# A change to a kernel

A Trainium2 kernel in raw Bass. Each change is traced through the code before it is run; then its result is given, and at the end why.

## The inputs

From the reference program:

~~~python
D_MODEL = 1024
BATCH = 1
SEQ = 256
DEPTH = 2
N_MIXERS = 3
Q_BLOCK = 128
ROPE_THETA = 500000.0
EPS = 1e-6
MAX_POS_OFFSET = 4096
SB_HEADS = 8
SB_HEAD_DIM = D_MODEL // SB_HEADS
MLA_HEADS = 8
MLA_Q_LORA = 256
MLA_KV_LORA = 128
MLA_NOPE_DIM = 128
MLA_ROPE_DIM = 64
MLA_V_DIM = D_MODEL // MLA_HEADS
DSA_HEADS = 8
DSA_KV_HEADS = 2
DSA_HEAD_DIM = 128
DSA_ROT_DIM = DSA_HEAD_DIM // 4
IDX_HEADS = 8
IDX_DIM = 64
IDX_ROT_DIM = IDX_DIM // 4
DSA_TOPK_MAX = 256
DSA_IN_WIDTH = (DSA_HEADS * DSA_HEAD_DIM + 2 * DSA_KV_HEADS * DSA_HEAD_DIM
                + IDX_HEADS * IDX_DIM + IDX_DIM + IDX_HEADS)
D_FF = 2816
N_EXPERTS = 8
TOP_K = 2
D_FF_EXPERT = 1408
kernel_name = 'hybrid_sb_mla_dsa_moe_adaln'
_drawn_inputs = setup_inputs
def setup_inputs(seed: int = 0) -> dict:
    key = jax.random.key(seed)
    keys = iter(jax.random.split(key, 40))
    def nrm(shape, scale):
        return jax.random.normal(next(keys), shape, jnp.float32) * scale
    def gain(shape):
        return 1.0 + nrm(shape, 0.02)
    d = D_MODEL
    n_a, n_b, n_c = _n_layers_of(N_MIXERS, 0), _n_layers_of(N_MIXERS, 1), _n_layers_of(N_MIXERS, 2)
    n_dense, n_moe = _n_layers_of(2, 0), _n_layers_of(2, 1)
    x = nrm((BATCH, SEQ, d), 1.0)
    c = nrm((BATCH, d), 1.0)
    offset = jax.random.randint(next(keys), (BATCH, 1), 0, MAX_POS_OFFSET, dtype=jnp.int32)
    positions = offset + jnp.arange(SEQ, dtype=jnp.int32)[None, :]
    return {
        'x': x,
        'c': c,
        'positions': positions,
        'ada_w': nrm((DEPTH, d, 6 * d), 0.5 * d ** -0.5),
        'ada_b': nrm((DEPTH, 6 * d), 0.02),
        'norm_g': gain((DEPTH, 4, d)),
        'sb_w_in': nrm((n_a, d, 3 * SB_HEADS * SB_HEAD_DIM), d ** -0.5),
        'sb_w_out': nrm((n_a, SB_HEADS * SB_HEAD_DIM, d), (SB_HEADS * SB_HEAD_DIM) ** -0.5),
        'mla_w_in': nrm((n_b, d, MLA_Q_LORA + MLA_KV_LORA + MLA_ROPE_DIM), d ** -0.5),
        'mla_g_q': gain((n_b, MLA_Q_LORA)),
        'mla_w_q_up': nrm((n_b, MLA_Q_LORA, MLA_HEADS * (MLA_NOPE_DIM + MLA_ROPE_DIM)), MLA_Q_LORA ** -0.5),
        'mla_g_kv': gain((n_b, MLA_KV_LORA)),
        'mla_w_kv_up': nrm((n_b, MLA_KV_LORA, MLA_HEADS * (MLA_NOPE_DIM + MLA_V_DIM)), MLA_KV_LORA ** -0.5),
        'mla_w_out': nrm((n_b, MLA_HEADS * MLA_V_DIM, d), (MLA_HEADS * MLA_V_DIM) ** -0.5),
        'dsa_w_in': nrm((n_c, d, DSA_IN_WIDTH), d ** -0.5),
        'dsa_g_kidx': gain((n_c, IDX_DIM)),
        'dsa_w_out': nrm((n_c, DSA_HEADS * DSA_HEAD_DIM, d), (DSA_HEADS * DSA_HEAD_DIM) ** -0.5),
        'ffn_w_gu': nrm((n_dense, d, 2 * D_FF), d ** -0.5),
        'ffn_w_down': nrm((n_dense, D_FF, d), D_FF ** -0.5),
        'moe_w_router': nrm((n_moe, d, N_EXPERTS), d ** -0.5),
        'moe_b_router': nrm((n_moe, N_EXPERTS), 0.01),
        'moe_w_gu': nrm((n_moe, N_EXPERTS, d, 2 * D_FF_EXPERT), d ** -0.5),
        'moe_w_down': nrm((n_moe, N_EXPERTS, D_FF_EXPERT, d), D_FF_EXPERT ** -0.5),
    }
def setup_inputs(seed=0):
    import zlib
    import numpy as np
    out = dict(_drawn_inputs(seed))
    spreads = {}
    factors = {'mla_g_q': 5.632, 'mla_g_kv': 3.383, 'moe_b_router': 3.139}
    for name, (base, spread) in spreads.items():
        noise = np.random.default_rng([zlib.crc32(name.encode()), seed]).standard_normal(out[name].shape)
        drawn = base * np.exp(spread * noise) if base else spread * noise
        out[name] = __import__('jax').numpy.asarray(drawn.astype(out[name].dtype))
    for name, factor in factors.items():
        out[name] = (out[name] * factor).astype(out[name].dtype)
    return out
~~~

## The kernel

This version passes the check below. Parts that the changes do not touch are left out, as marked.

~~~python
from contextlib import ExitStack
import concourse.bass as bass
from concourse import mybir
F32 = mybir.dt.float32
F32R = mybir.dt.float32r
I32 = mybir.dt.int32
ALU = mybir.AluOpType
ACT = mybir.ActivationFunctionType
AX = mybir.AxisListType
P = 128
T = 256
TC = T // P
D = 1024
DC = D // P
# ... lines 15 to 20 left out
QL, KVL, NOPE, ROPE = 256, 128, 128, 64
HR = ROPE // 2
MLA_IN = QL + KVL + ROPE
QW = NOPE + ROPE
KVW = 2 * P
E = 8
# ... lines 27 to 35 left out
NEG = -1.0e30
# ... lines 37 to 42 left out
NROWS = 21
def trunk(nc, x_d, c_d, pos_d, ada_w, ada_b, norm_g, sb_w_in, sb_w_out, mla_w_in, mla_g_q, mla_w_q_up,
# ... lines 45 to 108 left out
    with ctx:
        cursor = [(nc.sbuf_base + 63) // 32 * 32]
        def sb(name, shape, dt=F32, at=None):
            if at is None:
                at = cursor[0]
                cursor[0] += (4 * piece_elems(shape[1:]) + 31) // 32 * 32
            return nc.alloc_sbuf_tensor_at(name, shape, dt, offset=at)
# ... lines 116 to 120 left out
        xhat = sb("xhat", [P, TC, D])
        hT_at = cursor[0]
        hT_hi = sb("hT_hi", [P, DC, T], F32R)
        hT_lo = sb("hT_lo", [P, DC, T], F32R)
        gate = [sb(f"gate{w}", [P, D]) for w in range(2)]
        rows = sb("rows", [NROWS, D])
        ident = sb("ident", [P, P])
        ones = sb("ones", [P, P])
        neg_ge = sb("neg_ge", [P, P])
        neg_one = sb("neg_one", [P, P])
        before = sb("before", [P, P])
        causal = sb("causal", [P, P])
        cols = sb("cols", [P, DC, NROWS])
        lat_rows = sb("lat_rows", [3, P])
        lat_g = sb("lat_g", [P, 3])
        cond = sb("cond", [P, DC])
        shift = sb("shift", [P, 4, DC])
        scale = sb("scale", [P, 4, DC])
# ... lines 139 to 141 left out
        freq = sb("freq", [1, HR])
        pos_i = sb("pos_i", [P, TC], I32)
        pos_f = sb("pos_f", [P, TC])
        ang = sb("ang", [P, 2, TC, HR])
# ... lines 146 to 166 stand in the diff
        chosen = sb("chosen", [P, 2, TC, E])
        row_f = sb("row_f", [P, 2, TC])
        blank = sb("blank", [P, D])
        row_in = sb("row_in", [P, 2 * TC], I32)
        row_out = sb("row_out", [P, 2 * TC], I32)
        count_f = sb("count_f", [P, 1])
        n_last = sb("n_last", [P, 1], I32)
        acc_at = cursor[0]
        acc = sb("acc", [P, 6 * D])
        base = cursor[0]
        t32 = sb("t32", [P, DC, T], at=base + 36864)
        junk = sb("junk", [P, D], at=base)
        v0 = sb("v0", [P, TC, D], at=base)
        qkT = sb("qkT", [P, SB_H, 2 * T], at=base + 8192)
        stick = [sb(f"stick{g}", [P, 4, 3, P], at=base + 24576 + 6144 * g) for g in range(2)]
        gT_hi = sb("gT_hi", [P, FC, T], F32R, at=base)
        gT_lo = sb("gT_lo", [P, FC, T], F32R, at=base + 22528)
        hid = [sb(f"hid{b}", [P, 2, T], at=xhat_at + 2048 * b) for b in range(2)]
        qn = sb("qn", [P, TC, MLA_H * QW], at=base)
        kvn = sb("kvn", [P, TC, MLA_H * KVW], at=base + 12288)
        lat = sb("lat", [P, TC, QL + KVL], at=base + 28672)
        kr = sb("kr", [P, TC, ROPE], at=base + 31744)
        cT = sb("cT", [P, 3, T], at=base + 32256)
        cT_hi = sb("cT_hi", [P, 3, T], F32R, at=base + 35328)
        cT_lo = sb("cT_lo", [P, 3, T], F32R, at=base + 38400)
        krT = sb("krT", [ROPE, T], at=base + 41472)
        rt = sb("rt", [P, 4, MLA_H, HR], at=xhat_at)
        prob0 = sb("prob0", [P, 4, 3, P], at=base + 35328)
        prob1 = sb("prob1", [P, 4, 3, P], at=base + 28672)
        prob = [prob0, prob1]
        qnT = sb("qnT", [P, MLA_H, T], at=hT_at)
        knT = sb("knT", [P, MLA_H, T], at=hT_at + 8192)
        qrT = sb("qrT", [ROPE, MLA_H, T], at=acc_at)
        nmax = sb("nmax", [P, 2, TC, 4], at=base + 42496)
        psum_p = sb("psum_p", [P, 2, TC, 4], at=base + 42560)
        rsum = sb("rsum", [P, 2, TC, 4], at=base + 42624)
        xe_in = sb("xe_in", [P, D], at=base)
        ysb = sb("ysb", [P, D], at=base + 4096)
        xe32 = sb("xe32", [P, DC, P], at=base + 8192)
        xe_hi = sb("xe_hi", [P, DC, P], F32R, at=base + 12288)
        xe_lo = sb("xe_lo", [P, DC, P], F32R, at=base + 16384)
        eT_hi = sb("eT_hi", [P, EFC, P], F32R, at=base + 20480)
# ... lines 209 to 215 stand in the diff
        NB = 3
        m_hi = w_hi + [sb("m_hi2", [P, PIECE], F32R, at=acc_at + 8192)]
        m_lo = w_lo + [sb("m_lo2", [P, PIECE], F32R, at=acc_at + 16384)]
        x_rows = nc.dram_tensor("x_rows", [(VISITS + 1) * P, D], F32, kind="Internal").ap()
        y_rows = nc.dram_tensor("y_rows", [(VISITS + 1) * P, D], F32, kind="Internal").ap()
        assert base + 45056 <= nc.sbuf_usable_end, (base, nc.sbuf_usable_end)
        ps = ctx.enter_context(nc.psum_tensor("ps", [P, 8, 512], F32))
        def sem(name):
            return ctx.enter_context(nc.semaphore(name))
        landed = [sem(f"landed{r}") for r in range(R)]
        s_x, s_rows, s_small, s_out = sem("s_x"), sem("s_rows"), sem("s_small"), sem("s_out")
# ... lines 227 to 229 left out
        consts, idn = sem("consts"), sem("idn")
# ... lines 231 to 236 left out
        mod_mm, mod_ok = sem("mod_mm"), sem("mod_ok")
# ... lines 238 to 241 left out
        xhat_done = sem("xhat_done")
        tr_done = sem("tr_done")
        t_done, hThi, hTlo = sem("t_done"), sem("hThi"), sem("hTlo")
# ... lines 245 to 252 left out
        lat_ok, lat_T, cT_ok, cThi, cTlo = sem("lat_ok"), sem("lat_T"), sem("cT_ok"), sem("cThi"), sem("cTlo")
        ev_q, ev_kv, rope_ok = sem("ev_q"), sem("ev_kv"), sem("rope_ok")
        qT_mm, qT_ok, kT_mm, kT_ok = sem("qT_mm"), sem("qT_ok"), sem("kT_mm"), sem("kT_ok")
# ... lines 256 to 267 stand in the diff
                                              sem("e_glo"))
        e_y, e_blank = sem("e_y"), sem("e_blank")
        filled, total = [], [0] * R
# ... lines 271 to 285 left out
        def chain(eng, step_sem):
            count = [0]
            def link(ins):
                ins.then_inc(step_sem, 1)
                count[0] += 1
                eng.wait_ge(step_sem, count[0])
            return link
        block = ctx.enter_context(nc.Block())
        @block.sync
        def _(sp):
# ... lines 296 to 302 left out
            sp.wait_ge(consts, 7)
            for rows_d in (x_rows, y_rows):
                sp.dma_start(rows_d.rearrange("(p v) n -> p v n", p=P),
                             blank[:, :].unsqueeze(1).broadcast_to([P, VISITS + 1, D])).then_inc(s_blank, 16)
# ... lines 307 to 318 left out
        def _(pool):
            pool.memset(ones[:, :], 1.0).then_inc(consts, 1)
            pool.memset(neg_one[:, :], -1.0).then_inc(consts, 1)
            pool.memset(blank[:, :], 0.0).then_inc(consts, 1)
            pool.memset(causal[:, :], 0.0).then_inc(consts, 1)
# ... lines 324 to 331 stand in the diff
            pool.affine_select(out=neg_ge[:, :], in_=neg_one[:, :], compare_op=ALU.is_ge, fill=0.0, base=0,
                               pattern=[[-1, P]], channel_multiplier=1).then_inc(consts, 1)
            pool.affine_select(out=before[:, :], in_=ones[:, :], compare_op=ALU.is_gt, fill=0.0, base=0,
# ... lines 335 to 340 stand in the diff
                    for b in (0, 2):
                        pool.affine_select(out=stick[g][:, :, b, :], in_=stick[g][:, :, b, :], compare_op=ALU.is_gt,
                                           fill=0.0, base=0, pattern=[[0, 4], [1, P]], channel_multiplier=-1)\
# ... lines 344 to 346 left out
            for r in range(2):
                for c in range(TC):
                    n = TC * r + c
                    pool.indirect_dma_start(x_rows, bass.IndirectOffsetOnAxis(ap=row_in[:, n:n + 1], axis=0),
                                            xhat[:, c, :], None).then_inc(s_rows_x, 16)
# ... lines 352 to 374 left out
        def _(act):
            link = chain(act, act_step)
            act.dma_start(x[:, :, :], x_d[0].rearrange("(c p) n -> p c n", p=P)).then_inc(s_x, 16)
            act.dma_start(lat_rows[0:2, :], mla_g_q[0].rearrange("(k n) -> k n", n=P)).then_inc(s_lat, 16)
            act.dma_start(lat_rows[2:3, :], mla_g_kv).then_inc(s_lat, 16)
            act.dma_start(freq[:, :], inv_freq).then_inc(s_lat, 16)
# ... lines 381 to 388 stand in the diff
                if m >= 2:
                    act.wait_ge(used, m - 1)
                cols_n = piece_elems(stream[n][3])
                act.activation(w_hi[m % 2][:, 0:cols_n], ring[n % R][:, 0:cols_n], ACT.Copy).then_inc(hi_done, 1)
# ... lines 393 to 419 left out
            def modulated_hi(v):
                for b in range(4):
                    act.wait_ge(t_done, 4 * v + b + 1)
                    act.activation(hT_hi[:, 2 * b:2 * b + 2, :], t32[:, 2 * b:2 * b + 2, :], ACT.Copy)\
                        .then_inc(hThi, 1)
            def gain(n, w, b0):
                act.wait_ge(gate_mm, n + 1)
                act.activation(gate[w][:, :].rearrange("p (a b) -> p a b", a=2), ps[:, b0:b0 + 2, :],
                               ACT.Copy).then_inc(gain_ok, 1)
            def head_hi(g, n):
                act.wait_ge(pv_mm, n + 1)
                act.activation(hT_hi[:, 4 * g:4 * g + 4, :], ps[:, 4 * g:4 * g + 4, 0:T], ACT.Copy).then_inc(oT_hi, 1)
            act.wait_ge(consts, 1)
            warm(ACT.Silu)
            act.wait_ge(cols_ok, 1)
            act.activation(cond[:, :], cols[:, :, COND_ROW], ACT.Silu).then_inc(cond_ok, 1)
# ... lines 436 to 454 left out
            for g in range(6):
# ... lines 456 to 459 left out
                for b in range(2):
                    if g < 4:
                        s, h = g // 2, 4 * (g % 2) + 2 * b
                        act.activation(qkT[:, h:h + 2, s * T:(s + 1) * T],
                                       ps[:, 2 * g + b, :].rearrange("p (a t) -> p a t", a=2), ACT.Copy,
                                       scale=(float(P) ** -0.5 if s == 0 else 1.0)).then_inc(ev_qkv, 1)
# ... lines 466 to 491 left out
            def g_hi(j):
                act.wait_ge(hid_ok, j + 1)
                act.activation(gT_hi[:, 2 * j:2 * j + 2, :], hid[j % 2][:, :, :], ACT.Copy).then_inc(gThi, 1)
# ... lines 495 to 527 left out
            act.activation(cT_hi[:, :, :], cT[:, :, :], ACT.Copy).then_inc(cThi, 1)
            hi(M + 4)
            for u in range(2):
                act.wait_ge(used, M + 3 + u)
                for c in range(TC):
                    for s in range(2):
                        act.activation(qn[:, c, u * 768 + s * 384:u * 768 + (s + 1) * 384],
                                       ps[:, 4 * (1 - u) + 2 * c + s, 0:384], ACT.Copy,
                                       scale=float(QW) ** -0.5).then_inc(ev_q, 1)
            act.wait_ge(used, M + 5)
            for c in (1, 0):
                for s in range(4):
                    act.activation(kvn[:, c, s * 512:(s + 1) * 512], ps[:, 4 * c + s, :], ACT.Copy).then_inc(ev_kv, 1)
            act.wait_ge(qT_mm, 1)
            act.activation(qnT[:, :, :].rearrange("p (b a) t -> p b (a t)", b=4), ps[:, 4:8, :], ACT.Copy)\
                .then_inc(qT_ok, 1)
            act.wait_ge(rT_mm, 1)
            act.activation(qrT[:, :, :].rearrange("p (b a) t -> p b (a t)", b=4), ps[0:ROPE, 4:8, :], ACT.Copy)\
# ... lines 546 to 555 left out
                                   accum_out=psum_p[:, g, 1, h:h + 1]).then_inc(exp_ok, 1)
            for g in range(2):
                head_hi(g, 2 + g)
            for k in range(2, 4):
# ... lines 560 to 567 stand in the diff
                n_c = piece_elems(expert_piece(0, k % NK)[1])
                act.activation(m_hi[k % NB][:, 0:n_c], ring[(N0 + k) % R][:, 0:n_c], ACT.Copy).then_inc(hi_done, 1)
            ehi(0, 0)
            ehi(0, 1)
            warm(ACT.Exp)
            act.wait_ge(lg_mm, 1)
            act.wait_ge(wt_a, 1)
            act.activation(wt[:, 1, :], diff[:, :], ACT.Exp).then_inc(wt_ok, 1)
# ... lines 576 to 578 left out
            def x_half(n, b):
                act.wait_ge(e_xT, n + b + 1)
                for a in range(4):
                    k = 4 * b + a
                    ins = act.activation(xe32[:, k, :], ps[:, 1 + 2 * b, a * P:(a + 1) * P], ACT.Identity,
                                         scale=scale[:, 3, k:k + 1], bias=shift[:, 3, k:k + 1])
                ins.then_inc(e_t, 1)
                act.wait_ge(e_t, n + b + 1)
                act.activation(xe_hi[:, 4 * b:4 * b + 4, :], xe32[:, 4 * b:4 * b + 4, :], ACT.Copy).then_inc(e_xhi, 1)
            def y_out(n):
                act.wait_ge(used, n)
                act.activation(ysb[:, :].rearrange("p (a b) -> p a b", a=2), ps[:, 6:8, :], ACT.Copy).then_inc(e_y, 1)
# ... lines 591 to 595 left out
            def visit_hi(i, more):
# ... lines 597 to 601 left out
                def eg_hi(j):
                    act.wait_ge(e_hidT, EG * i + j + 1)
                    act.activation(eT_hi[:, f0[j]:f0[j] + EW[j], :].rearrange("p a b -> p (a b)"),
                                   ps[:, 2 * j, 0:gw[j]], ACT.Copy).then_inc(e_ghi, 1)
# ... lines 606 to 640 left out
        def _(dve):
            link = chain(dve, dve_step)
            pieces = [0]
            def lo(m):
# ... lines 645 to 649 left out
                dve.tensor_tensor(w_lo[m % 2][:, 0:cols_n], ring[n % R][:, 0:cols_n],
                                  w_hi[m % 2][:, 0:cols_n].bitcast(F32), ALU.subtract).then_inc(freed, 1)
            def ada(count):
                for _ in range(count):
# ... lines 654 to 659 left out
                    if k == 0:
                        dve.tensor_scalar(dst, ring[n % R][:, :], cond[:, 0:1], None, ALU.mult).then_inc(freed, 1)
                    else:
                        dve.wait_ge(freed, n)
                        dve.scalar_tensor_tensor(dst, ring[n % R][:, :], cond[:, k:k + 1], dst, ALU.mult,
                                                 ALU.add).then_inc(freed, 1)
            def mean_square(u, c, width):
                dve.wait_ge(ss_done, TC * u + c + 1)
                dve.tensor_scalar(ssq[:, u, c:c + 1], ssq[:, u, c:c + 1], 1.0 / width, EPS, ALU.mult, ALU.add)\
# ... lines 669 to 676 left out
            def normalise(u):
                if u == 0:
                    dve.wait_ge(s_x, 16)
                for c in range(TC):
                    rms(u, c, D)
                    dve.tensor_scalar(xhat[:, c, :], x[:, c, :], rstd[:, u, c:c + 1], None, ALU.mult)\
                        .then_inc(xhat_done, 1)
            def modulated(v, between=()):
                def cut(b):
                    dve.wait_ge(hThi, 4 * v + b + 1)
                    dve.tensor_tensor(hT_lo[:, 2 * b:2 * b + 2, :], t32[:, 2 * b:2 * b + 2, :],
                                      hT_hi[:, 2 * b:2 * b + 2, :].bitcast(F32), ALU.subtract).then_inc(hTlo, 1)
                for b in range(4):
                    dve.wait_ge(tr_done, 4 * v + b + 1)
                    for a in range(2):
                        k = 2 * b + a
                        ins = dve.tensor_scalar(t32[:, k, :], ps[:, b, a * T:(a + 1) * T], scale[:, v, k:k + 1],
                                                shift[:, v, k:k + 1], ALU.mult, ALU.add)
                    ins.then_inc(t_done, 1)
# ... lines 696 to 706 stand in the diff
            def gate_rows(n, w, b0):
                dve.wait_ge(gain_ok, n + 1)
                dve.wait_ge(gate_mm, n + 1)
                g = gate[w][:, :].rearrange("p (a b) -> p a b", a=2)
                dve.tensor_tensor(g, ps[:, b0:b0 + 2, :], g, ALU.mult).then_inc(gate_ok, 1)
            def residual(q, u, srcs, w):
                for c in range(TC):
                    rms(u, c, D)
                    dst, g = xhat[:, c, :], gate[w][:, :]
                    if len(srcs[c].shape) == 3:
                        dst, g = (a.rearrange("p (a b) -> p a b", a=2) for a in (dst, g))
                    link(dve.scalar_tensor_tensor(dst, srcs[c], rstd[:, u, c:c + 1], g, ALU.mult, ALU.mult))
                    dve.tensor_tensor(x[:, c, :], x[:, c, :], xhat[:, c, :], ALU.add).then_inc(x_done, 1)
                dve.wait_ge(x_done, TC * (q + 1))
            def head_lo(g, n):
                dve.wait_ge(oT_hi, n + 1)
                dve.tensor_tensor(hT_lo[:, 4 * g:4 * g + 4, :], ps[:, 4 * g:4 * g + 4, 0:T],
                                  hT_hi[:, 4 * g:4 * g + 4, :].bitcast(F32), ALU.subtract).then_inc(oT_lo, 1)
            dve.wait_ge(rowsT, 1)
            dve.tensor_copy(cols[:, :, :], ps[:, 5, 0:DC * NROWS].rearrange("p (k r) -> p k r", k=DC)).then_inc(cols_ok, 1)
# ... lines 727 to 729 left out
            ada(DC - 2)
            lo(0)
            mod_cols(0, 4)
            modulated(0)
# ... lines 734 to 739 left out
            dve.wait_ge(s_small, 48)
# ... lines 741 to 788 left out
            def g_lo(j):
                dve.wait_ge(gThi, j + 1)
                dve.tensor_tensor(gT_lo[:, 2 * j:2 * j + 2, :], hid[j % 2][:, :, :],
                                  gT_hi[:, 2 * j:2 * j + 2, :].bitcast(F32), ALU.subtract).then_inc(gTlo, 1)
            for j in range(FG):
# ... lines 794 to 800 left out
                dve.tensor_tensor(hid[j % 2][:, :, :], hid[j % 2][:, :, :],
                                  ps[:, 2 * (j % 2) + 1, :].rearrange("p (a t) -> p a t", a=2), ALU.mult)\
# ... lines 803 to 814 left out
            lo(M)
            residual(1, 3, [ps[:, 0:2, :], ps[:, 2:4, :]], 1)
            normalise(4)
# ... lines 818 to 823 stand in the diff
                for u, c, width in latents:
                    part(u, c, width)
            dve.wait_ge(rstd_done, TC * 7)
            for c in range(TC):
                dve.tensor_scalar(lat[:, c, 0:QL], ps[:, c, 0:QL], rstd[:, 5, c:c + 1], None, ALU.mult)
                dve.tensor_scalar(lat[:, c, QL:QL + KVL], ps[:, c, QL:QL + KVL], rstd[:, 6, c:c + 1], None, ALU.mult)
                ins = dve.tensor_copy(kr[:, c, :], ps[:, c, QL + KVL:MLA_IN])
            ins.then_inc(lat_ok, 1)
            gate_rows(2, 0, 4)
            lo(M + 3)
            dve.wait_ge(lat_T, 1)
            for k in range(3):
# ... lines 836 to 843 stand in the diff
            def rotate(x1, x2, cos, sin, t):
                dve.tensor_tensor(t[0], x1, cos, ALU.mult)
                dve.tensor_tensor(t[1], x2, sin, ALU.mult)
                dve.tensor_tensor(t[2], x2, cos, ALU.mult)
                link(dve.tensor_tensor(t[3], x1, sin, ALU.mult))
                dve.tensor_tensor(x1, t[0], t[1], ALU.subtract)
                return dve.tensor_tensor(x2, t[2], t[3], ALU.add)
            for c in range(TC):
                link(rotate(kr[:, c, 0:HR], kr[:, c, HR:ROPE], trig[:, 0, c, :], trig[:, 1, c, :],
                            [rt[:, n, 0, :] for n in range(4)]))
            dve.wait_ge(ev_q, 8)
            for c in range(TC):
                q = qn[:, c, :].rearrange("p (h w) -> p h w", h=MLA_H)
                cos, sin = (trig[:, s, c, :].unsqueeze(1).broadcast_to([P, MLA_H, HR]) for s in range(2))
                ins = rotate(q[:, :, NOPE:NOPE + HR], q[:, :, NOPE + HR:QW], cos, sin, [rt[:, n, :, :] for n in range(4)])
                if c + 1 < TC:
                    link(ins)
# ... lines 861 to 864 left out
            dve.tensor_copy(krT[:, :], ps[0:ROPE, 0, 0:T]).then_inc(rT_d, 1)
# ... lines 866 to 868 left out
            for g in range(2):
# ... lines 870 to 872 left out
                link(dve.tensor_tensor(prob[g][:, :, 0, :], sc[:, :, 0, :],
                                       causal[:, :].unsqueeze(1).broadcast_to([P, 4, P]), ALU.add))
                link(dve.tensor_tensor(prob[g][:, :, 2, :], sc[:, :, 2, :],
                                       causal[:, :].unsqueeze(1).broadcast_to([P, 4, P]), ALU.add))
                dve.tensor_reduce(nmax[:, g, 0, :], prob[g][:, :, 0, :], AX.X, ALU.max, negate=True)
                dve.tensor_reduce(nmax[:, g, 1, :], prob[g][:, :, 1:3, :].rearrange("p h b n -> p h (b n)"), AX.X,
                                  ALU.max, negate=True).then_inc(smax_ok, 1)
            for g in range(2):
                dve.wait_ge(exp_ok, 8 * (g + 1))
                link(dve.reciprocal(rsum[:, g, :, :], psum_p[:, g, :, :]))
                dve.tensor_tensor(prob[g][:, :, 0, :], prob[g][:, :, 0, :],
                                  rsum[:, g, 0, :].unsqueeze(2).broadcast_to([P, 4, P]), ALU.mult)
                late = prob[g][:, :, 1:3, :].rearrange("p h b n -> p h (b n)")
                dve.tensor_tensor(late, late, rsum[:, g, 1, :].unsqueeze(2).broadcast_to([P, 4, 2 * P]),
                                  ALU.mult).then_inc(prob_ok, 1)
# ... lines 888 to 891 left out
            for g in range(2):
                head_lo(g, 2 + g)
            lo(M + 2)
# ... lines 895 to 904 stand in the diff
                dve.tensor_tensor(m_lo[k % NB][:, 0:n_c], ring[(N0 + k) % R][:, 0:n_c],
# ... lines 906 to 944 stand in the diff
            link(dve.tensor_scalar(wt[:, 0, :], wt[:, 1, :], 1.0, None, ALU.add))
            link(dve.reciprocal(wt[:, 0, :], wt[:, 0, :]))
            link(dve.tensor_tensor(wt[:, 1, :], wt[:, 1, :], wt[:, 0, :], ALU.mult))
            def x_lo(n, b):
                dve.wait_ge(e_xhi, n + b + 1)
                dve.tensor_tensor(xe_lo[:, 4 * b:4 * b + 4, :], xe32[:, 4 * b:4 * b + 4, :],
                                  xe_hi[:, 4 * b:4 * b + 4, :].bitcast(F32), ALU.subtract).then_inc(e_xlo, 1)
# ... lines 952 to 958 left out
            def visit_lo(i, more):
                def times_up(j):
                    dve.wait_ge(e_sil, EG * i + j + 1)
                    dve.tensor_tensor(ehid[j % 2][:, 0:gw[j]], esil[j % 2][:, 0:gw[j]], ps[:, 2 * j + 1, 0:gw[j]],
                                      ALU.mult).then_inc(e_hid, 1)
                def eg_lo(j):
# ... lines 965 to 967 left out
                    dve.tensor_tensor(out, ps[:, 2 * j, 0:gw[j]], hi, ALU.subtract).then_inc(e_glo, 1)
# ... lines 969 to 990 left out
            for c in range(TC):
                dve.wait_ge(s_yof, 64)
                link(dve.tensor_scalar(macc[:, c, :], y_of[:, 0, c, :], wt[:, 0, c:c + 1], None, ALU.mult))
                dve.scalar_tensor_tensor(macc[:, c, :], y_of[:, 1, c, :], wt[:, 1, c:c + 1], macc[:, c, :], ALU.mult,
                                         ALU.add).then_inc(comb_ok, 1)
# ... lines 996 to 999 left out
        def _(pe):
# ... lines 1001 to 1020 left out
            def product_T(m, k0, b0, begin, end):
# ... lines 1022 to 1024 left out
                for f in range(4):
                    o = ps[:, b0 + f // 2, (f % 2) * T:(f % 2 + 1) * T]
                    for k in range(4):
                        w_h, w_l = bh[:, k, f * P:(f + 1) * P], bl[:, k, f * P:(f + 1) * P]
                        pe.matmul(o, w_h, hT_lo[:, k0 + k, :], start=(begin and k == 0 and f % 2 == 0), stop=False,
                                  skip_group_check=True)
                        pe.matmul(o, w_h, hT_hi[:, k0 + k, :], start=False, stop=False, skip_group_check=True)
                        ins = pe.matmul(o, w_l, hT_hi[:, k0 + k, :], start=False,
                                        stop=(end and k == 3 and f % 2 == 1), skip_group_check=True)
                ins.then_inc(used, 1)
            def transpose_xhat(v):
                for c in range(TC):
                    pe.wait_ge(xhat_done, TC * v + c + 1)
                    for b in range(4):
                        for a in range(2):
                            k = 2 * b + a
                            ins = pe.transpose(ps[:, b, a * T + c * P:a * T + (c + 1) * P],
# ... lines 1042 to 1052 stand in the diff
            def gate_spread(l, w, b0):
                s = 3 * w + 2
                for a in range(2):
                    pe.matmul(ps[:, b0 + a, :], ones[:, :], acc[:, s * D + a * 512:s * D + (a + 1) * 512],
                              start=True, stop=False)
                    pe.matmul(ps[:, b0 + a, :], ident[0:NROWS, 6 * l + s:6 * l + s + 1].to_broadcast([NROWS, P]),
                              rows[0:NROWS, a * 512:(a + 1) * 512], start=False, stop=True)
                for a in range(2):
                    r = 12 + 4 * l + 2 * w + 1
                    ins = pe.matmul(ps[:, b0 + 2 + a, :], ident[0:NROWS, r:r + 1].to_broadcast([NROWS, P]),
                                    rows[0:NROWS, a * 512:(a + 1) * 512], start=True, stop=True)
                ins.then_inc(gate_mm, 1)
            def ada_ready(l, thirds):
                pe.wait_ge(freed, ada_no[(l, thirds, DC - 1)] + 1)
            def bank(base_, step):
                return lambda c: ps[:, base_ + step * c, :]
            pe.wait_ge(idn, 1)
            pe.wait_ge(consts, 10)
            pe.wait_ge(s_rows, 16 * 3)
            for k in range(DC):
                ins = pe.transpose(ps[:, 5, k * NROWS:(k + 1) * NROWS], rows[0:NROWS, k * P:(k + 1) * P],
                                   ident[0:NROWS, 0:NROWS])
            ins.then_inc(rowsT, 1)
            transpose_xhat(0)
            def keep_clock(n):
                for _ in range(n):
                    pe.matmul(ps[:, 7, 0:P], ones[:, :], ones[:, :], start=True, stop=True)
            for k in range(3, DC):
# ... lines 1081 to 1085 left out
            for g in range(4):
                for h in range(2):
                    if g == 0:
                        pe.wait_ge(hTlo, 2 * h + 2)
                    if g == 2:
                        pe.wait_ge(mod_ok, 1)
                    product_T(2 * g + h, 4 * h, 2 * g, h == 0, h == 1)
                if g == 0:
                    pe.wait_ge(s_lat, 48)
                    pe.matmul(ps[:, 6, 0:HR], ones[0:1, :], freq[0:1, :], start=True, stop=True)
                    pe.transpose(ps[:, 6, HR:HR + 3], lat_rows[0:3, :], ident[0:3, 0:3]).then_inc(freqT, 1)
# ... lines 1097 to 1139 left out
            product(M + 1, 4, [(0, 512, bank(5, 2))], hT_hi, hT_lo, True, False)
# ... lines 1141 to 1143 left out
            product(M + 2, 0, [(0, 512, bank(4, 2))], hT_hi, hT_lo, False, True)
            ada_ready(0, 1)
            gate_spread(0, 0, 0)
            product(M + 3, 0, [(0, 512, bank(5, 2))], hT_hi, hT_lo, False, True, True)
            ada_ready(0, 2)
            pe.wait_ge(gate_ok, 1)
            mod_columns(1, 0)
            pe.wait_ge(mod_ok, 2)
# ... lines 1152 to 1154 left out
            for j in range(FG):
                if j >= 2:
                    pe.wait_ge(hid_ok, j - 1)
                for h in range(2):
                    if j == 0:
                        pe.wait_ge(hTlo, 6 + 2 * h)
# ... lines 1161 to 1163 left out
            halves = [(0, 512, bank(0, 2)), (512, 512, bank(1, 2))]
            for d in range(FG):
                pe.wait_ge(gTlo, d + 1)
                product(M + d, 2 * d, halves, gT_hi, gT_lo, d == 0, d == FG - 1, d == FG - 1)
# ... lines 1168 to 1179 stand in the diff
                for c in range(TC):
# ... lines 1181 to 1189 stand in the diff
            n = no_of[M + 4]
            pe.wait_ge(freed, n + 1)
            for c in range(TC):
                for s in range(4):
# ... lines 1194 to 1198 left out
            for h in range(MLA_H):
                for c in range(TC):
                    ins = pe.transpose(ps[:, 4 + h // 2, (h % 2) * T + c * P:(h % 2) * T + (c + 1) * P],
                                       qn[:, c, h * QW:h * QW + NOPE], ident[:, :])
            ins.then_inc(qT_mm, 1)
            pe.wait_ge(ev_kv, 8)
            for h in range(MLA_H):
                for c in range(TC):
                    ins = pe.transpose(ps[:, h // 2, (h % 2) * T + c * P:(h % 2) * T + (c + 1) * P],
                                       kvn[:, c, h * KVW:h * KVW + NOPE], ident[:, :])
# ... lines 1209 to 1211 left out
            for h in range(MLA_H):
                for c in range(TC):
                    ins = pe.transpose(ps[0:ROPE, 4 + h // 2, (h % 2) * T + c * P:(h % 2) * T + (c + 1) * P],
                                       qn[:, c, h * QW + NOPE:(h + 1) * QW], ident[:, :])
            ins.then_inc(rT_mm, 1)
            pe.wait_ge(kT_ok, 1)
            for c in range(TC):
                ins = pe.transpose(ps[0:ROPE, 0, c * P:(c + 1) * P], kr[:, c, :], ident[:, :])
# ... lines 1220 to 1222 left out
            for g in range(2):
                for h in range(4 * g, 4 * g + 4):
                    for q0, o, keys in ((0, ps[:, h, 0:P], P), (P, ps[:, h, P:3 * P], T)):
# ... lines 1226 to 1228 left out
            for g in range(2):
                pe.wait_ge(prob_ok, g + 1)
                for h in range(4):
                    for b in range(3):
                        ins = pe.transpose(ps[:, 4 * g + h, b * P:(b + 1) * P], prob[g][:, h, b, :], ident[:, :])
# ... lines 1234 to 1236 left out
                weighted_values(g, prob, lambda c, h: kvn[:, c, h * KVW + NOPE:(h + 1) * KVW])
            pe.wait_ge(oT_lo, 4)
            M = first["mla_out"]
# ... lines 1240 to 1268 stand in the diff
            def turn_x(n, b):
                for a in range(4):
                    k = 4 * b + a
                    ins = pe.transpose(ps[:, 1 + 2 * b, a * P:(a + 1) * P], xe_in[:, k * P:(k + 1) * P], ident[:, :])
# ... lines 1273 to 1383 left out
~~~

## The check

Each version is built for the chip and then run in the instruction-level simulator with its race detector on. The run must end, and the outputs must be finite and agree with the reference within bounds. A version can fail by a data race, a semaphore race, a deadlock, NaN or inf, wrong values, a read of memory that it has not written, or a refusal by the build. The simulator fills memory that was never written with NaN and refuses most reads of bytes that still belong to an earlier tile.

## Change 1, to the kernel above

~~~diff
--- before.py
+++ after.py
@@ -146,21 +146,21 @@
         turns = sb("turns", [P, 2, TC, HR])
         trig = sb("trig", [P, 2, TC, HR])
         wr = sb("wr", [P, DC, E])
-        wr_hi = sb("wr_hi", [P, DC, E], F32R)
-        wr_lo = sb("wr_lo", [P, DC, E], F32R)
-        br = sb("br", [E, 1])
+        wr_mod = sb("wr_mod", [P, DC, E])
+        br = sb("br", [1, E])
+        lg_add = sb("lg_add", [P, E])
+        ones_r = sb("ones_r", [P, P], F32R)
+        before_r = sb("before_r", [P, P], F32R)
         lg = sb("lg", [P, TC, E])
-        top8 = sb("top8", [P, TC, 8])
-        eq = sb("eq", [P, TC, E])
-        eight = sb("eight", [P, E])
-        kmax = sb("kmax", [P, TC, 8])
-        one1 = sb("one1", [P, TC, E])
-        one2 = sb("one2", [P, TC, E])
-        lg2 = sb("lg2", [P, TC, E])
-        top8b = sb("top8b", [P, TC, 8])
+        earlier = sb("earlier", [P, E, E])
+        above = sb("above", [P, TC, E, E])
+        level = sb("level", [P, TC, E, E])
+        rank = sb("rank", [P, TC, E])
+        one = sb("one", [P, 2, TC, E])
+        gap = sb("gap", [P, TC, E])
         diff = sb("diff", [P, TC])
         wt = sb("wt", [P, 2, TC])
-        member = sb("member", [P, TC, E])
+        member = sb("member", [P, TC, E], F32R)
         row_of = sb("row_of", [P, E])
         over = sb("over", [P, TC, E])
         place = sb("place", [P, TC, E])
@@ -209,7 +209,7 @@
         eT_lo = sb("eT_lo", [P, EFC, P], F32R, at=base + 26112)
         esil = [sb(f"esil{b}", [P, 512], at=base + 31744 + 2048 * b) for b in range(2)]
         ehid = [sb(f"ehid{b}", [P, 512], at=base + 35840 + 2048 * b) for b in range(2)]
-        lgT = sb("lgT", [E, T], at=acc_at + 2048)
+        xT32 = sb("xT32", [P, TC, DC, P], at=base + 36864)
         mjunk = sb("mjunk", [P, D], at=acc_at + 4096)
         y_of = sb("y_of", [P, 2, TC, D], at=hT_at)
         macc = sb("macc", [P, TC, D], at=base)
@@ -256,12 +256,13 @@
         rT_mm, rT_a, rT_d = sem("rT_mm"), sem("rT_a"), sem("rT_d")
         s_mm, smax_ok, exp_ok, prob_ok, pT_mm, pT_ok = (sem("s_mm"), sem("smax_ok"), sem("exp_ok"),
                                                         sem("prob_ok"), sem("pT_mm"), sem("pT_ok"))
+        xr_mm, xr_a, xr_d, bias_mm, bias_ok, mod_r = (sem("xr_mm"), sem("xr_a"), sem("xr_d"), sem("bias_mm"),
+                                                      sem("bias_ok"), sem("mod_r"))
         lg_mm, wt_a, wt_ok, member_ok, pos_mm, visit_ok = (sem("lg_mm"), sem("wt_a"), sem("wt_ok"),
                                                            sem("member_ok"), sem("pos_mm"), sem("visit_ok"))
         row_ok, s_rows_x, s_xe, comb_ok = sem("row_ok"), sem("s_rows_x"), sem("s_xe"), sem("comb_ok")
         s_blank = sem("s_blank")
         s_y, s_ylast, s_yof = sem("s_y"), sem("s_ylast"), sem("s_yof")
-        wr_cut, lgT_mm, lgT_ok = sem("wr_cut"), sem("lgT_mm"), sem("lgT_ok")
         dve_step, act_step = sem("dve_step"), sem("act_step")
         e_xT, e_t, e_xhi, e_xlo = sem("e_xT"), sem("e_t"), sem("e_xhi"), sem("e_xlo")
         e_sil, e_hid, e_hidT, e_ghi, e_glo = (sem("e_sil"), sem("e_hid"), sem("e_hidT"), sem("e_ghi"),
@@ -324,8 +325,7 @@
             pool.memset(ident[:, :], 0.0).then_inc(consts, 1)
             pool.iota(row_of[:, :], pattern=[[P, E]], base=0, channel_multiplier=0,
                       allow_small_or_imprecise_dtypes=True).then_inc(consts, 1)
-            pool.iota(eight[:, :], pattern=[[-1, E]], base=E, channel_multiplier=0,
-                      allow_small_or_imprecise_dtypes=True).then_inc(consts, 1)
+            pool.memset(earlier[:, :, :], 1.0).then_inc(consts, 1)
             pool.wait_ge(consts, 7)
             pool.affine_select(out=ident[:, :], in_=ident[:, :], compare_op=ALU.not_equal, fill=1.0, base=0,
                                pattern=[[-1, P]], channel_multiplier=1).then_inc(idn, 1)
@@ -335,6 +335,8 @@
                                pattern=[[1, P]], channel_multiplier=-1).then_inc(consts, 1)
             pool.affine_select(out=causal[:, :], in_=causal[:, :], compare_op=ALU.is_ge, fill=NEG, base=0,
                                pattern=[[-1, P]], channel_multiplier=1).then_inc(consts, 1)
+            pool.affine_select(out=earlier[:, :, :], in_=earlier[:, :, :], compare_op=ALU.is_gt, fill=0.0, base=0,
+                               pattern=[[1, E], [-1, E]], channel_multiplier=0).then_inc(consts, 1)
             for n, g in enumerate((1, 0)):
                 for ready, masked in ((sp_ok, sp_masked), (a_ok, a_masked)):
                     pool.wait_ge(ready, n + 1)
@@ -381,8 +383,7 @@
             act.dma_start(pos_i[:, :], pos_d[0].rearrange("(c p) -> p c", p=P),
                           allow_slow_non_contiguous=True).then_inc(s_small, 16)
             act.dma_start(wr[:, :, :], w_router[0].rearrange("(k p) n -> p k n", p=P)).then_inc(s_small, 16)
-            act.dma_start(br[:, :], b_router.rearrange("o e -> e o"), allow_slow_non_contiguous=True)\
-                .then_inc(s_small, 16)
+            act.dma_start(br[:, :], b_router).then_inc(s_small, 16)
             def hi(m):
                 n = no_of[m]
                 wait_piece(act, n)
@@ -560,8 +561,10 @@
                 hi(M + k)
             warm(ACT.Sqrt)
             branch_squares(8, 7, 0, M + 3, mjunk)
-            modulated_hi(3)
-            act.activation(wr_hi[:, :, :], wr[:, :, :], ACT.Copy).then_inc(wr_cut, 1)
+            for c in range(TC):
+                act.wait_ge(xr_mm, 2 * c + 1)
+                act.activation(xT32[:, c, 0:4, :].rearrange("p k n -> p (k n)"), ps[:, 2 * c, :], ACT.Copy)\
+                    .then_inc(xr_a, 1)
             def ehi(i, k):
                 wait_expert_piece(act, i, k)
                 act.wait_ge(used, M0 + max(k - NB + 1, 0) + NK * i)
@@ -696,11 +699,11 @@
                     if b:
                         cut(b - 1)
                 cut(3)
-            def mod_cols(v, b):
+            def mod_cols(v, b, at=0):
                 l, w = divmod(v, 2)
                 dve.wait_ge(mod_mm, v + 1)
-                dve.tensor_tensor(shift[:, v, :], ps[:, b, 0:DC], cols[:, :, 6 * l + 3 * w], ALU.add)
-                link(dve.tensor_tensor(scale[:, v, :], ps[:, b, DC:2 * DC], cols[:, :, 6 * l + 3 * w + 1], ALU.add))
+                dve.tensor_tensor(shift[:, v, :], ps[:, b, at:at + DC], cols[:, :, 6 * l + 3 * w], ALU.add)
+                link(dve.tensor_tensor(scale[:, v, :], ps[:, b, at + DC:at + 2 * DC], cols[:, :, 6 * l + 3 * w + 1], ALU.add))
                 dve.scalar_tensor_tensor(scale[:, v, :], scale[:, v, :], 1.0, cols[:, :, 12 + 4 * l + 2 * w],
                                          ALU.add, ALU.mult).then_inc(mod_ok, 1)
                 dve.wait_ge(mod_ok, v + 1)
@@ -818,6 +821,7 @@
             mod_cols(2, 4)
             modulated(2)
             lo(M + 1)
+            mod_cols(3, 4, 2 * DC)
             lo(M + 2)
             latents = [(u, c, width) for u, width in ((5, QL), (6, KVL)) for c in range(TC)]
             for part in (mean_square, inverse_root):
@@ -836,8 +840,14 @@
                 ins = dve.tensor_scalar(cT[:, k, :], ps[:, 2 + k // 2, (k % 2) * T:(k % 2 + 1) * T], lat_g[:, k:k + 1],
                                         None, ALU.mult)
             ins.then_inc(cT_ok, 1)
+            dve.tensor_tensor(wr_mod[:, :, :], wr[:, :, :], scale[:, 3, :].unsqueeze(2).broadcast_to([P, DC, E]), ALU.mult)\
+                .then_inc(mod_r, 1)
             dve.wait_ge(cThi, 1)
             dve.tensor_tensor(cT_lo[:, :, :], cT[:, :, :], cT_hi[:, :, :].bitcast(F32), ALU.subtract).then_inc(cTlo, 1)
+            dve.wait_ge(bias_mm, 1)
+            dve.tensor_copy(lg_add[:, :], ps[:, 0, MLA_IN:MLA_IN + E]).then_inc(bias_ok, 1)
+            dve.tensor_copy(ones_r[:, :], ones[:, :])
+            dve.tensor_copy(before_r[:, :], before[:, :]).then_inc(mod_r, 1)
             lo(M + 4)
             dve.wait_ge(trig_ok, 1)
             dve.wait_ge(lat_ok, 1)
@@ -895,10 +905,9 @@
             lo(M + 3)
             residual(2, 7, [ps[:, 0:2, :], ps[:, 2:4, :]], 0)
             normalise(8)
-            mod_cols(3, 4)
-            modulated(3)
-            dve.wait_ge(wr_cut, 1)
-            dve.tensor_tensor(wr_lo[:, :, :], wr[:, :, :], wr_hi[:, :, :].bitcast(F32), ALU.subtract).then_inc(wr_cut, 1)
+            for c in range(TC):
+                dve.wait_ge(xr_mm, 2 * c + 2)
+                dve.tensor_copy(xT32[:, c, 4:8, :].rearrange("p k n -> p (k n)"), ps[:, 2 * c + 1, :]).then_inc(xr_d, 1)
             def elo(i, k):
                 dve.wait_ge(hi_done, M0 + k + 1 + NK * i)
                 n_c = piece_elems(expert_piece(0, k % NK)[1])
@@ -906,39 +915,40 @@
                                   m_hi[k % NB][:, 0:n_c].bitcast(F32), ALU.subtract).then_inc(freed, 1)
             elo(0, 0)
             elo(0, 1)
-            dve.wait_ge(lgT_mm, 1)
-            dve.tensor_scalar(lgT[:, :], ps[0:E, 2, 0:T], br[:, 0:1], None, ALU.add).then_inc(lgT_ok, 1)
             dve.wait_ge(lg_mm, 1)
-            link(dve.tensor_copy(lg[:, :, :], ps[:, 2, 0:TC * E].rearrange("p (c e) -> p c e", c=TC)))
-            def best(logits, top, one):
-                def both(step):
-                    step(0)
-                    link(step(1))
-                both(lambda c: dve.max(top[:, c, :], logits[:, c, :]))
-                both(lambda c: dve.scalar_tensor_tensor(eq[:, c, :], logits[:, c, :], top[:, c, 0:1], eight[:, :],
-                                                        ALU.is_equal, ALU.mult))
-                both(lambda c: dve.max(kmax[:, c, :], eq[:, c, :]))
-                both(lambda c: dve.tensor_scalar(one[:, c, :], eq[:, c, :], kmax[:, c, 0:1], None, ALU.is_equal))
-            best(lg, top8, one1)
-            link(dve.scalar_tensor_tensor(lg2[:, :, :].rearrange("p c e -> p (c e)"),
-                                          one1[:, :, :].rearrange("p c e -> p (c e)"), NEG,
-                                          lg[:, :, :].rearrange("p c e -> p (c e)"), ALU.mult, ALU.add))
-            best(lg2, top8b, one2)
-            dve.tensor_tensor(member[:, :, :], one1[:, :, :], one2[:, :, :], ALU.add).then_inc(member_ok, 1)
-            dve.tensor_tensor(diff[:, :], top8b[:, :, 0], top8[:, :, 0], ALU.subtract).then_inc(wt_a, 1)
+            dve.wait_ge(bias_ok, 1)
+            link(dve.tensor_tensor(lg[:, :, :], ps[:, 0, 0:TC * E].rearrange("p (c e) -> p c e", c=TC),
+                                   lg_add[:, :].unsqueeze(1).broadcast_to([P, TC, E]), ALU.add))
+            other = lg[:, :, :].unsqueeze(2).broadcast_to([P, TC, E, E])
+            own = lg[:, :, :].unsqueeze(3).broadcast_to([P, TC, E, E])
+            for c in range(TC):
+                dve.tensor_tensor(level[:, c, :, :], other[:, c, :, :], own[:, c, :, :], ALU.is_ge)
+            for c in range(TC):
+                ins = dve.tensor_tensor(above[:, c, :, :], other[:, c, :, :], own[:, c, :, :], ALU.is_gt)
+            link(ins)
+            link(dve.tensor_tensor(level[:, :, :, :], level[:, :, :, :],
+                                   earlier[:, :, :].unsqueeze(1).broadcast_to([P, TC, E, E]), ALU.mult))
+            link(dve.tensor_tensor(above[:, :, :, :], above[:, :, :, :], level[:, :, :, :], ALU.max))
+            link(dve.tensor_reduce(rank[:, :, :], above[:, :, :, :], AX.X, ALU.add))
+            dve.tensor_scalar(member[:, :, :], rank[:, :, :], 2.0, None, ALU.is_lt).then_inc(member_ok, 1)
+            for r in range(2):
+                ins = dve.tensor_scalar(one[:, r, :, :], rank[:, :, :], float(r), None, ALU.is_equal)
+            link(ins)
+            link(dve.tensor_tensor(gap[:, :, :], one[:, 1, :, :], one[:, 0, :, :], ALU.subtract))
+            link(dve.tensor_tensor(gap[:, :, :], gap[:, :, :], lg[:, :, :], ALU.mult))
+            dve.tensor_reduce(diff[:, :], gap[:, :, :], AX.X, ALU.add).then_inc(wt_a, 1)
             dve.wait_ge(pos_mm, 1)
-            dve.wait_ge(member_ok, 1)
-            where = ps[:, 2, 32:32 + TC * E].rearrange("p (c e) -> p c e", c=TC)
+            where = ps[:, 0, 32:32 + TC * E].rearrange("p (c e) -> p c e", c=TC)
             dve.tensor_scalar(over[:, :, :], where, float(CAP), float((E - 1) * CAP), ALU.is_ge, ALU.mult)
             link(dve.tensor_tensor(place[:, :, :], where, row_of[:, :].unsqueeze(1).broadcast_to([P, TC, E]), ALU.add))
             link(dve.tensor_tensor(place[:, :, :], place[:, :, :], over[:, :, :], ALU.add))
-            dve.tensor_tensor(chosen[:, 0, :, :], one1[:, :, :], place[:, :, :], ALU.mult)
-            link(dve.tensor_tensor(chosen[:, 1, :, :], one2[:, :, :], place[:, :, :], ALU.mult))
+            link(dve.tensor_tensor(chosen[:, :, :, :], one[:, :, :, :],
+                                   place[:, :, :].unsqueeze(1).broadcast_to([P, 2, TC, E]), ALU.mult))
             link(dve.tensor_reduce(row_f[:, :, :], chosen[:, :, :, :], AX.X, ALU.add))
             rows_flat = row_f[:, :, :].rearrange("p r c -> p (r c)")
             dve.tensor_copy(row_in[:, :], rows_flat).then_inc(row_ok, 1)
             dve.tensor_scalar(row_out[:, :], rows_flat, float(P), None, ALU.add).then_inc(row_ok, 1)
-            link(dve.tensor_reduce(count_f[:, :], ps[:, 2, 48:48 + E], AX.X, ALU.max))
+            link(dve.tensor_reduce(count_f[:, :], ps[:, 0, 48:48 + E], AX.X, ALU.max))
             link(dve.tensor_scalar(count_f[:, :], count_f[:, :], float(CAP), float(E), ALU.is_gt, ALU.mult))
             dve.tensor_scalar(n_last[:, :], count_f[:, :], float(E - 1), None, ALU.add).then_inc(visit_ok, 1)
             dve.wait_ge(wt_ok, 1)
@@ -1042,11 +1052,11 @@
                                                xhat[:, c, k * P:(k + 1) * P], ident[:, :])
                         if c + 1 == TC:
                             ins.then_inc(tr_done, 1)
-            def mod_columns(v, b):
+            def mod_columns(v, b, at=0):
                 l, w = divmod(v, 2)
                 for s in range(2):
                     for k in range(DC):
-                        ins = pe.matmul(ps[:, b, s * DC + k:s * DC + k + 1],
+                        ins = pe.matmul(ps[:, b, at + s * DC + k:at + s * DC + k + 1],
                                         acc[:, (3 * w + s) * D + k * P:(3 * w + s) * D + (k + 1) * P],
                                         ones[:, 0:1], start=True, stop=True)
                 ins.then_inc(mod_mm, 1)
@@ -1168,12 +1178,13 @@
             ada_ready(1, 2)
             pe.wait_ge(gate_ok, 2)
             mod_columns(2, 4)
+            mod_columns(3, 4, 2 * DC)
             transpose_xhat(2)
             M = first["mla_in"]
             for h in range(2):
                 pe.wait_ge(hTlo, 10 + 2 * h)
                 product(M + h, 4 * h, [(0, MLA_IN, lambda c: ps[:, c, 0:MLA_IN])], hT_hi, hT_lo, h == 0, h == 1)
-            pe.wait_ge(mod_ok, 3)
+            pe.wait_ge(mod_ok, 4)
             gate_spread(1, 0, 4)
             pe.wait_ge(lat_ok, 1)
             for k in range(3):
@@ -1181,9 +1192,16 @@
                     ins = pe.transpose(ps[:, 2 + k // 2, (k % 2) * T + c * P:(k % 2) * T + (c + 1) * P],
                                        lat[:, c, k * P:(k + 1) * P], ident[:, :])
             ins.then_inc(lat_T, 1)
+            pe.wait_ge(s_small, 48)
+            for k in range(DC):
+                pe.matmul(ps[:, 0, MLA_IN:MLA_IN + E], shift[:, 3, k:k + 1].to_broadcast([P, P]), wr[:, k, :],
+                          start=(k == 0), stop=False)
+            pe.matmul(ps[:, 0, MLA_IN:MLA_IN + E], ones[0:1, :], br[0:1, :], start=False, stop=True).then_inc(bias_mm, 1)
             pe.wait_ge(cTlo, 1)
             pe.wait_ge(gate_ok, 3)
             for u in range(2):
+                if u == 1:
+                    pe.wait_ge(bias_ok, 1)
                 product(M + 2 + u, 0, [(s * 384, 384, lambda c, s=s, u=u: ps[:, 4 * (1 - u) + 2 * c + s, 0:384])
                                        for s in range(2)], cT_hi, cT_lo, True, True)
             pe.wait_ge(ev_q, 8)
@@ -1240,29 +1258,30 @@
             for g in range(2):
                 for h in range(2):
                     product(M + 2 * g + h, 4 * h, [(0, 512, bank(g, 2))], hT_hi, hT_lo, h == 0, h == 1, g + h == 2)
-            mod_columns(3, 4)
-            transpose_xhat(3)
-            pe.wait_ge(hTlo, 16)
-            pe.wait_ge(wr_cut, 2)
-            for k in range(DC):
-                for a in (wr_lo, wr_hi):
-                    for b in (hT_lo, hT_hi):
-                        ins = pe.matmul(ps[0:E, 2, 0:T], a[:, k, :], b[:, k, :],
-                                        start=(k == 0 and a is wr_lo and b is hT_lo),
-                                        stop=(k == DC - 1 and a is wr_hi and b is hT_hi))
-            ins.then_inc(lgT_mm, 1)
-            pe.wait_ge(lgT_ok, 1)
-            for c in range(TC):
-                ins = pe.transpose(ps[:, 2, c * E:(c + 1) * E], lgT[:, c * P:(c + 1) * P], ident[0:E, 0:E])
+            for c in range(TC):
+                pe.wait_ge(xhat_done, TC * 3 + c + 1)
+                for b in range(2):
+                    for a in range(4):
+                        k = 4 * b + a
+                        ins = pe.transpose(ps[:, 2 * c + b, a * P:(a + 1) * P], xhat[:, c, k * P:(k + 1) * P], ident[:, :])
+                    ins.then_inc(xr_mm, 1)
+            pe.wait_ge(mod_r, 2)
+            for c in range(TC):
+                pe.wait_ge(xr_a, c + 1)
+                for k in range(DC):
+                    if k == 4:
+                        pe.wait_ge(xr_d, c + 1)
+                    ins = pe.matmul(ps[:, 0, c * E:(c + 1) * E], xT32[:, c, k, :], wr_mod[:, k, :],
+                                    start=(k == 0), stop=(k == DC - 1))
             ins.then_inc(lg_mm, 1)
             pe.wait_ge(member_ok, 1)
             for c in range(TC):
-                o = ps[:, 2, 32 + c * E:32 + (c + 1) * E]
+                o = ps[:, 0, 32 + c * E:32 + (c + 1) * E]
                 if c:
-                    pe.matmul(o, ones[:, :], member[:, 0, :], start=True, stop=False)
-                pe.matmul(o, before[:, :], member[:, c, :], start=(c == 0), stop=True)
-            for c in range(TC):
-                ins = pe.matmul(ps[:, 2, 48:48 + E], ones[:, :], member[:, c, :], start=(c == 0), stop=(c == TC - 1))
+                    pe.matmul(o, ones_r[:, :], member[:, 0, :], start=True, stop=False)
+                pe.matmul(o, before_r[:, :], member[:, c, :], start=(c == 0), stop=True)
+            for c in range(TC):
+                ins = pe.matmul(ps[:, 0, 48:48 + E], ones_r[:, :], member[:, c, :], start=(c == 0), stop=(c == TC - 1))
             ins.then_inc(pos_mm, 1)
             pe.wait_ge(mod_ok, 4)
             gate_spread(1, 1, 4)
~~~

### Trace

1. Hunks in order.
 - SBUF names: `wr_hi`, `wr_lo`, `top8`, `eq`, `eight`, `kmax`, `one1`, `one2`, `lg2` and `top8b` go. `wr_mod`, `lg_add`, `ones_r`, `before_r`, `earlier`, `above`, `level`, `rank`, `one` and `gap` come. `br` becomes [1, E] and `member` becomes F32R.
 - `lgT` goes, and `xT32` [P, TC, DC, P] is placed at base+36864.
 - Semaphores `xr_mm`, `xr_a`, `xr_d`, `bias_mm`, `bias_ok`, `mod_r` come; `wr_cut`, `lgT_mm`, `lgT_ok` go.
 - Pool: the iota of `eight` becomes a memset of `earlier`, and one more affine_select increments `consts`.
 - ACT: plain load of `br`; `modulated_hi(3)` becomes two copies into `xT32`.
 - DVE: `mod_cols` takes a column offset; `mod_cols(3, 4, 2 * DC)` moves up to the MLA input. `wr_mod`, `lg_add`, `ones_r` and `before_r` are made there. The router is rewritten with ranks.
 - PE: `mod_columns(3, 4, 2 * DC)` follows `mod_columns(2, 4)`. A bias product goes into bank 0, cols 448:456. Raw transposes go into banks 0..3, logits into bank 0, and positions move from bank 2 to bank 0.

2. Space. The new sizes are +256 `wr_mod`, +32 `lg_add`, +1024 for the two F32R squares and +1536 for `earlier` to `gap`. The removals are 512 and 480. The net is +1856 bytes per partition. Ring depth R and some allocations are left out, so the total cannot be formed. `xT32` takes 2·8·128·4 = 8192 bytes and ends at base+45056, exactly the asserted end.

3. Does `xT32` overwrite live bytes? It covers parts of `prob0`, `cT_hi`, `cT_lo`, `krT`, `nmax`, `psum_p` and `rsum`. Both writers wait on `xr_mm`, which follows `pe.wait_ge(xhat_done, TC * 3 + c + 1)`. That follows `residual(2, ...)`, which consumes the output projection made from those buffers. `ehid` overlaps `xT32` too, but its writes belong to the visits, later on DVE than its wait for `lg_mm`.

4. `consts`. Seven first increments remain, since the memset stands in for the iota. Then four follow instead of three, 11 in total. PE waits for 10, and the tenth is `causal`; the `earlier` select is the eleventh. Does anything order it before the DVE read of `earlier`? Pool issues its stick masks afterwards, and their consumers lie far ahead of the router. The waits on those masks are left out, but the masked matrices are needed by the first attention. The select itself reads the memset behind `pool.wait_ge(consts, 7)`.

5. Is the acc data ready for the early `mod_columns(3)`? It reads (3·1+s)·D, that is columns 3D to 5D. By the layer-0 pattern, third 0 precedes the first modulation, third 1 the first gate and third 2 `mod_columns(1, 0)`. `ada_ready(1, 2)` stands just before, so all six sections are finished.

6. PSUM bank 4 around the two modulations. PE runs this:
 `mod_columns(2, 4)`, whose last matmul gives `mod_mm` = 3, then at once `mod_columns(3, 4, 2 * DC)`.
 The first writes bank 4, cols 0..15. The second writes bank 4, cols 16..31: s=0, k=0 is col 16; s=0, k=7 is col 23; s=1, k=7 is col 31. Its last matmul gives `mod_mm` = 4.
 DVE runs `mod_cols(2, 4)`: `dve.wait_ge(mod_mm, v + 1)` with v=2 passes at 3, then it reads `ps[:, b, at:at + DC]` (bank 4, cols 0..7) and cols 8..15.
 Does a wait separate these reads from the sixteen writes into cols 16..31? PE has none between the two calls, and DVE's threshold is 3, not 4. The bytes are disjoint, but the bank and all four quadrants are the same. The Trainium skill's PSUM page says a TensorE write and a VectorE access to one bank and quadrant collide even on disjoint columns, and asks for guarding by bank. This is an unordered pair.

7. How likely is overlap in time? DVE reaches `mod_cols(2, 4)` after `residual(1, ...)` and `normalise(4)`, while PE may run both calls during that work. A time-based detector could therefore miss it; an ordering-based one would not. The second read, `mod_cols(3, 4, 2 * DC)`, waits for 4, and the next bank-4 writer waits `mod_ok` 4, so that side is ordered.

8. Bias product. Bank 0 still held the latents, and `lat_ok` shows they were read. PE writes cols 448:456, and DVE copies after `bias_mm`. PE's u=1 product writes banks 0..3, cols 0:384, after `bias_ok`. Those columns never meet 448:456, so this wait guards the bank. DVE increments `cTlo` before waiting for `bias_mm`, and PE issues the bias before waiting for `cTlo`, so no cycle forms. `s_small` reaches 48 with three loads.

9. Raw transposes. Bank 2c goes to ACT and 2c+1 to DVE. `xr_mm` takes values 1, 2, 3, 4; ACT waits 1 and 3, DVE waits 2 and 4. The logits write bank 0 after `xr_a` ≥ 1, ACT's only read of bank 0. `mod_r` reaches 2 from `wr_mod` and `before_r`; `ones_r` precedes the latter on DVE.

10. Values. Logits equal Σ xhat·(scale·wr) + Σ shift·wr + br, the same algebra as before. `earlier[i, j]` keeps 1 where i−j>0, so ties favour the lower expert. Rank 0 and rank 1 select the top two, and `diff` is second minus first. `member` holds 0 or 1, exact in F32R, and the count matmuls pair F32R with F32R. The Trainium skill does not state a width rule for F32R at N=8.

11. Router chain. `link(ins)` after the two `above` writes follows the `level` writes on the same queue. `level`, `above`, `rank`, `one`, `gap` are each linked before use. Mixed broadcasts are split per c; the unsplit operands merge to two free dimensions. Bank 0 is next used in visits whose operands pass through `x_lo`, later on DVE than the read of cols 48:56.

12. Removed waits: `hTlo` 16, `lgT_ok`, `wr_cut` and `tr_done` for v=3 leave with their increments, and no printed wait still expects them.

13. Weighing. The one concrete fault is step 6: PE writing bank 4 while nothing orders DVE's read of the same bank. The doubt is whether the detector judges banks by order or by timed overlap. Space and narrow F32R matmuls are smaller unknowns. The forecast is a race reported at `mod_cols(2, 4)` against `mod_columns(3, 4, 2 * DC)`.

Verdict before the run: it fails with a data race (chance of passing: 42 in 100).

### Result

The version failed with a data race.

~~~text
PsumBankConflict: PSUM bank conflict (core 0): DVE READ(ps) and the earlier PE WRITE(ps) both use PSUM bank 4, partitions 0-31, and nothing orders them: the earlier instruction is PE instruction #2123 and engine DVE is only synchronized with PE instructions through #2107.
Prior Instruction I-4745 :  PE Matmult out=[dt.float32@ps_set+2079:[[4096, 128], [1, 1]]] in=[dt.float32@ones_67_set:[[128, 128], [1, 1]], dt.float32@acc_113_set+4992:[[6144, 128], [1, 128]]] start_tensor_calc=True stop_tensor_calc=True tile_size=(128, 128) tile_position=(0, 0)  update:S[mod_mm]++1
Current Instruction I-2034 : DVE TensorTensor wait:S[mod_mm]>=3 out=[dt.float32@shift_76_set+16:[[32, 128], [1, 8]]] in=[dt.float32@ps_set+2048:[[4096, 128], [1, 8]], dt.float32@cols_72_set+6:[[168, 128], [21, 8]]] op=AluOpType.add 
~~~

## Trying a fix

Step 6 found this: PE #2107 is the last matmul that `mod_mm` 3 covers, and #2123, sixteen later, ends `mod_columns(3, 4, 2 * DC)`. DVE's `shift` read must wait for count 4. Waiting there lets PE run on unheld.

~~~diff
--- before.py
+++ after.py
@@ -819,4 +819,5 @@
             residual(1, 3, [ps[:, 0:2, :], ps[:, 2:4, :]], 1)
             normalise(4)
+            dve.wait_ge(mod_mm, 4)
             mod_cols(2, 4)
             modulated(2)
~~~

Count 4 comes from #2123, so all bank-4 writes of both calls precede both DVE reads, and `gate_spread(1, 0, 4)` still waits for `mod_ok` 4. No cycle forms: PE reaches count 4 without a wait after `mod_columns(2, 4)`, and space is unchanged. The run stopped here, so the bias product, the narrow F32R matmuls and the order of `earlier` before DVE remain untested; from the code their waits look sufficient. Chance of passing: 83 in 100.

The patched version passed the check.

The pass confirms that ordering all 32 matmuls before the DVE reads of both `mod_cols` calls clears the conflict in the simulator; the patched version was not run on a chip. This cures the fault and keeps the whole change. It gives up the overlap of `mod_cols(2, 4)` with the second group. "must wait for count 4" is too strong: `pe.wait_ge(mod_ok, 3)` between the two PE calls would also order them, by holding PE.

## Why change 1 failed

The deciding rule, in the message and the Trainium skill's PSUM page, is that accesses are guarded by bank and quadrant. In the kernel before the change, `gate_spread(1, 0, 4)` waited for `mod_ok` 3, and `mod_columns(3, 4)` came later still.

A chip is exposed too. By that page, a TensorE write that overlaps in time with a VectorE read of the same bank and quadrant raises `PSUM_COLLISION`, and the read mostly gets wrong data. Whether the two overlap in time there was not run.

The trace in hindsight. The forecast was right, and step 6 decided it. Step 7 left open whether the detector judges by order or by timed overlap; "nothing orders them" settles that it goes by order. The pass of the patched version settles, for the simulator and build only, the doubts of steps 2 and 10 about space and F32R matmuls with N=8. Step 2 could form no total, step 4 leaned on mask waits that are left out, step 5 took the layer-0 order of thirds as a pattern, and step 11 leaned on visit code partly left out. Step 3's list of overlapped tiles leaves out `t32`, which has exactly the range of `xT32`, and `gT_lo`; both are last read before `residual(2, ...)`.

To carry over. When a change makes a second group of matmuls follow into the PSUM bank and quadrants that another engine reads after the first group, check that a wait orders that read before the second group or after it; fresh columns in the same bank and quadrants do not separate them.
